# A change to a kernel

A Trainium2 kernel in raw Bass. Each change is traced through the code before it is run; then its result is given, and at the end why.

## The inputs

From the reference program:

~~~python
D_MODEL = 2048
BATCH = 1
SEQ = 256
DEPTH = 1
GDN_HEADS = 8
GDN_DK = 128
GDN_DV = 128
GDN_CONV = 5
GDN_CHUNK = 64
DIFF_HEADS = 8
DIFF_DH = 64
DIFF_DV = 2 * DIFF_DH
Q_BLOCK = 128
N_GROUPS = 4
EXPERTS_PER_GROUP = 8
N_EXPERTS = N_GROUPS * EXPERTS_PER_GROUP
TOP_K = 2
D_EXPERT = 512
MOE_TOKEN_BLOCK = 1024
EPS = 1e-6
GDN_QK = GDN_HEADS * GDN_DK
GDN_V = GDN_HEADS * GDN_DV
DIFF_QK = DIFF_HEADS * 2 * DIFF_DH
DIFF_V = DIFF_HEADS * DIFF_DV
SPLITS = [GDN_QK, GDN_QK, GDN_V, GDN_V, 2 * GDN_HEADS, 2 * GDN_HEADS,
          DIFF_QK, DIFF_QK, DIFF_V, D_MODEL, D_MODEL]
D_IN = sum(SPLITS)
kernel_name = "hybrid_gdn_diffattn_hiermoe_encoder"
F32 = jnp.float32
_drawn_inputs = setup_inputs
def setup_inputs(seed: int = 0) -> dict:
    key = jax.random.key(seed)
    ks = jax.random.split(key, 24)
    nrm = lambda k, shape, scale: jax.random.normal(k, shape, F32) * scale
    gain = lambda k, shape: 1.0 + 0.01 * jax.random.normal(k, shape, F32)
    dt = jnp.exp(jax.random.uniform(ks[5], (DEPTH, 2, GDN_HEADS), F32, math.log(1e-3), math.log(1e-1)))
    return {
        "x": nrm(ks[0], (BATCH, SEQ, D_MODEL), 1.0),
        "g_mix": gain(ks[1], (DEPTH, D_MODEL)),
        "w_in": nrm(ks[2], (DEPTH, D_MODEL, D_IN), D_MODEL ** -0.5),
        "conv_w": nrm(ks[3], (DEPTH, GDN_CONV, 2 * GDN_QK + GDN_V), GDN_CONV ** -0.5),
        "a_log": jnp.log(jax.random.uniform(ks[4], (DEPTH, 2, GDN_HEADS), F32, 1.0, 16.0)),
        "dt_bias": dt + jnp.log(-jnp.expm1(-dt)),
        "gdn_norm_w": gain(ks[6], (DEPTH, GDN_DV)),
        "diff_lambda": nrm(ks[7], (DEPTH, 4, DIFF_DH), 0.1),
        "diff_norm_w": gain(ks[8], (DEPTH, DIFF_DV)),
        "w_branch_a": nrm(ks[9], (DEPTH, GDN_V, D_MODEL), GDN_V ** -0.5),
        "w_branch_d": nrm(ks[10], (DEPTH, DIFF_V, D_MODEL), DIFF_V ** -0.5),
        "w_out": nrm(ks[11], (DEPTH, D_MODEL, D_MODEL), D_MODEL ** -0.5),
        "g_ffn": gain(ks[12], (DEPTH, D_MODEL)),
        "w_group": nrm(ks[13], (DEPTH, D_MODEL, N_GROUPS), D_MODEL ** -0.5),
        "b_group": nrm(ks[14], (DEPTH, N_GROUPS), 0.01),
        "w_router": nrm(ks[15], (DEPTH, D_MODEL, N_EXPERTS), D_MODEL ** -0.5),
        "b_router": nrm(ks[16], (DEPTH, N_EXPERTS), 0.01),
        "w_exp_gate": nrm(ks[17], (DEPTH, N_EXPERTS, D_MODEL, D_EXPERT), D_MODEL ** -0.5),
        "w_exp_up": nrm(ks[18], (DEPTH, N_EXPERTS, D_MODEL, D_EXPERT), D_MODEL ** -0.5),
        "w_exp_down": nrm(ks[19], (DEPTH, N_EXPERTS, D_EXPERT, D_MODEL), D_EXPERT ** -0.5),
        "g_final": gain(ks[20], (D_MODEL,)),
    }
def setup_inputs(seed=0):
    import zlib
    import numpy as np
    out = dict(_drawn_inputs(seed))
    spreads = {}
    factors = {'g_mix': 2.763,
     'gdn_norm_w': 3.866,
     'diff_norm_w': 5.784,
     'g_ffn': 3.082,
     'b_group': 3.436,
     'b_router': 3.916,
     'g_final': 5.763}
    for name, (base, spread) in spreads.items():
        noise = np.random.default_rng([zlib.crc32(name.encode()), seed]).standard_normal(out[name].shape)
        drawn = base * np.exp(spread * noise) if base else spread * noise
        out[name] = __import__('jax').numpy.asarray(drawn.astype(out[name].dtype))
    for name, factor in factors.items():
        out[name] = (out[name] * factor).astype(out[name].dtype)
    return out
~~~

## The kernel

This version passes the check below. Parts that the changes do not touch are left out, as marked.

~~~python
import math
from contextlib import ExitStack
import concourse.bass as bass
from concourse import mybir
F32 = mybir.dt.float32
F32R = mybir.dt.float32r
I32 = mybir.dt.int32
ALU = mybir.AluOpType
ACT = mybir.ActivationFunctionType
AX = mybir.AxisListType
P = 128
D = 2048
T = 256
TT = T // P
KC = D // P
HEADS = 8
DK = 128
CH = 64
DH = 64
NG, EPG = 4, 8
NE = NG * EPG
FE = 512
SLOTS = 64
ROUNDS = T // SLOTS
EPS = 1e-6
LAM_INIT = 0.8 - 0.6 * math.exp(-0.3 * 0)
QK = HEADS * DK
OFF_Q, OFF_K, OFF_V, OFF_Z = 0, QK, 2 * QK, 3 * QK
OFF_AB = 4 * QK
OFF_AQ = OFF_AB + 4 * HEADS
OFF_AK, OFF_AV = OFF_AQ + QK, OFF_AQ + 2 * QK
OFF_GA = OFF_AQ + 3 * QK
OFF_GD = OFF_GA + D
NB = 512
BLOCKS = [("q", OFF_Q, 0), ("k", OFF_K, 0), ("v", OFF_V, 0), ("z", OFF_Z, 0), ("z", OFF_Z + NB, 1),
# ... lines 36 to 39 left out
QKV_THERE = (3, 10)
Z_THERE = (4, 5)
MIX_FROM, GDN_AGAIN, ATT_FROM = 3, 10, 16
CONV = ("q", "k", "v")
TAPS = 5
TOKEN_MAJOR = ("z", "av")
LEVELS = 6
GDN = {"norm": (3, 2, 2), "decay": (4, 3, 1), "gram": (5, 0, 0), "first": (0, 1, 1)}
for _l in range(1, LEVELS):
    GDN[f"lt{_l}"] = (1, 1, 1) if _l <= 2 else (0, 1, 0)
    GDN[f"sub{_l}"] = (2, 0, 1) if _l < LEVELS - 1 else (1, 0, 0)
GDN |= {"uw": (1, 1, 0), "s0": (2, 0, 0), "v1": (2, 0, 0), "s1": (4, 0, 0), "v2": (2, 0, 0),
        "s2": (4, 0, 0), "v3": (2, 0, 0), "out": (6, 1, 1), "turn": (0, 1, 0)}
ATT = {"score": (10, 4, 0), "pT": (0, 1, 0), "pv": (3, 0, 0)}
ATT_END = {"norm": (2, 1, 0), "turn": (0, 1, 0)}
GDN_BATCHES = HEADS // 2
RESTS, ATT_RESTS = {"uw": 1, "out": 2}, {"norm": 4}
DIAG = 7
HT_MADE = [DIAG + 3] + [DIAG + 5 + 3 * k for k in range(7)]
HT_LOW = [DIAG + 6 + 3 * k for k in range(7)] + [DIAG + 25]
PARTS_ACT, SET_ACT = 13, 18
AB_PARTS, AB_X, G_READY, GC_READY, COLS_READY = 33, 41, 43, 50, 51
SMALL_ALL = 16 * 10
ROUTE_ACT = 15
LG_COPIED, GROUP_MAX, TOP_TWO, MASK_READY, RANK_READ, LOW_READY, ROUTE_FLAG = 3, 11, 27, 30, 35, 37, 55
FINAL_ROWS = 7
SCATTER = [(t, j) for j in range(4) for t in range(TT)]
def conv_blocks(b):
    return sum(kind in CONV for kind, _, _ in BLOCKS[:b + 1])
def chunk_of(direction, step):
    return divmod(step if direction == 0 else T // CH - 1 - step, 2)
class StageCounts:
    def __init__(self, stages):
        self.before = {}
        at = [0, 0, 0, 0]
        for key, ops in stages:
            self.before[key] = tuple(at)
            at = [a + b for a, b in zip(at, (*ops, 1))]
        self.total = tuple(at)
    def value(self, engine, key, k=0):
        return self.before[key][("dve", "act", "pool", "pe").index(engine)] + k
GDN_STAGES = [((b, s), ops) for b in range(GDN_BATCHES) for s, ops in GDN.items()]
ATT_STAGES = [((0, "score"), ATT["score"])]
# ... lines 83 to 87 left out
def stage_order():
# ... lines 89 to 93 left out
    for b in range(len(BLOCKS)):
# ... lines 95 to 110 left out
        if BLOCKS[b][0] in CONV:
            conv = [("conv", b, k) for k in range(TAPS + 1)]
    assert not gdn and not att
    return order
ORDER = stage_order()
SLOT = 4096
RING = 0
SETUP = 4096
G_E, G_LT, G_EG, G_AT, G_UT, G_T, G_TT, G_Z = 0, 512, 1024, 2048, 2560, 3072, 3584, 4096
G_XV, G_XK, G_KS, G_U, G_WT = (4608 + 1024 * i for i in range(5))
G_S = G_WT + 1024
G_KTM = G_S + 1536
G_VTM = G_KTM + 512
A_OD = 8192
A_TMP = A_OD + 2048
UNIT = 2048
UNIT_RING = 12288
QKV = UNIT_RING + 3 * UNIT
ZS = QKV + 3072
AQK = ZS + 2048
X2 = AQK + 2048
YA = AQK + 6144
YD = YA + 2048
CONST = YD + 2048
W_ROUTE = 6 * SLOT
MOE = YA
LATE = CONST + 512
SMALL = LATE + 2560
WORDS = 37520
PARTS = 2 * 4096
STAGE = 1024
STAGES = 6
R_STAGE = PARTS
R_AB = R_STAGE + STAGES * STAGE
R_WORDS = R_AB + 1024
LEAD = 6
C_IDENT, C_BEFORE, C_ONES, C_IOTA = 0, 128, 256, 384
C_TWICE = C_IOTA + 64
C_TRI = C_TWICE + 64
C_TRI64 = C_TRI + 512
C_LEVEL = C_TRI64 + 128
C_DIST = C_LEVEL + 2 * LEVELS * CH
N_CONST = C_DIST + 512
assert CONST + C_TRI == LATE and CONST + N_CONST <= SMALL
def constants():
    import numpy as np
    c = np.zeros((P, N_CONST), np.float32)
    i = np.arange(P)
    r, n = i[:, None], i[None, :]
    same = (r // CH) == (n // CH)
    c[:, C_IDENT:C_IDENT + 128] = r == n
# ... lines 162 to 181 left out
def encoder(nc, x, g_mix, w_in, conv_w, a_log, dt_bias, gdn_norm_w, diff_lambda, diff_norm_w,
# ... lines 183 to 185 left out
    with ctx:
        def sem(name):
            return ctx.enter_context(nc.semaphore(name))
        arena = ctx.enter_context(nc.sbuf_tensor("arena", [P, WORDS], F32))
        rounded = ctx.enter_context(nc.sbuf_tensor("rounded", [P, R_WORDS], F32R))
        banks = ctx.enter_context(nc.psum_tensor("banks", [P, 8, 512], F32))
        PROJ, MIX = 0, 4
        def at(off, *shape, tensor=None):
            n = math.prod(shape)
            v = (arena if tensor is None else tensor)[:, off:off + n]
            names = "abcde"[:len(shape)]
            if len(shape) > 1:
                v = v.rearrange(f"p ({' '.join(names)}) -> p {' '.join(names)}",
                                **dict(zip(names[:-1], shape[:-1])))
            return v
        def bank(i):
            return banks[:, i, :]
        def spread(ap, *shape):
            return ap.unsqueeze(len(shape)).broadcast_to([P, *shape])
# ... lines 205 to 209 left out
        before = at(CONST + C_BEFORE, 128)
# ... lines 211 to 215 left out
        def take(*shape):
            v = at(small[0], *shape)
            small[0] += math.prod(shape)
            assert small[0] <= WORDS
            return v
        def take_early(*shape):
            v = at(early[0], *shape)
            early[0] += math.prod(shape)
            assert early[0] <= SMALL
            return v
        gmix_c, gffn_c = take(KC), take(KC)
# ... lines 227 to 237 left out
        glast = take(2, 2, 2, 2)
        o_ss, o_r = take(4), take(4)
        mx, nmx, sums, rs, rl = take(4), take(4), take(4), take(4), take(2)
        od_ss, od_r = take(16), take(16)
        w_route = at(W_ROUTE, KC, NG + NE)
        x_sb = at(X2, TT, D)
        row_diag, rstd_row = at(RING, TT, P), at(RING + T, T)
        set_junk = [at(SETUP + 2048 * (t + 1), D) for t in range(TT)]
        w_ab = at(SETUP, KC, 32)
        conv_rows, gffn_rows = at(SETUP + 512, P), at(SETUP + 640, P)
        lam_in, lam_p = at(SETUP + 768, 4, 64), at(SETUP + 1024, 2, 64)
        hT = at(YA, KC, T)
        h_part = [at(4096 * i, KC, T, tensor=rounded) for i in range(2)]
        y_part = [[at(4096 * i + 2048 * br, HEADS, T, tensor=rounded) for i in range(2)] for br in range(2)]
        w_part = [[at(R_STAGE + STAGE * i + 512 * k, NB, tensor=rounded) for k in range(2)] for i in range(STAGES)]
        ab_part = [at(R_AB + 512 * i, KC, 32, tensor=rounded) for i in range(2)]
        qT, kT, vT = (at(QKV + 1024 * i, HEADS // 2, T) for i in range(3))
        zs = at(ZS, TT, QK)
        aq, ak = at(AQK, HEADS, T), at(AQK + 2048, HEADS, T)
        av = at(AQK + 4096, TT, QK)
        def gate(br, k):
            n = 4 * br + k
            return at(QKV + 1024 * n if n < 2 else 1024 * (n - 2), 4 * T)
        ya, yd = at(YA, HEADS, T), at(YD, HEADS, T)
        g_sq = at(G_KS, 2, 2, T)
        g_E, g_LT, g_AT, g_UT, g_T, g_TT, g_Z = (
            at(o, 2, 2, 2, CH) for o in (G_E, G_LT, G_AT, G_UT, G_T, G_TT, G_Z))
        g_EG, g_XV, g_XK, g_KS, g_U = (at(o, 2, 2, 2, P) for o in (G_EG, G_XV, G_XK, G_KS, G_U))
        g_WT = at(G_WT, 2, 2, 2, 2, CH)
        g_S = at(G_S, 2, 2, 3, P)
        g_k, g_v = at(G_KTM, 2, 2, P), at(G_VTM, 2, 2, P)
        g_kT = at(G_U, 2, T)
        g_o, g_osq = at(G_XV, 2, 2, P), at(G_XV + 512, 2, 2, P)
        a_od = at(A_OD, TT, HEADS, P)
        a_s = at(A_TMP, TT, 2, T)
        a_p, a_pT = at(A_TMP + 1024, TT, T), at(A_TMP + 1536, 2, TT, P)
        a_sq = at(A_OD - 2 * P, TT, P)
        h2_part = [at(4096 * i, TT, KC, P, tensor=rounded) for i in range(2)]
        h2T = at(YA, KC, T)
        pick = at(R_AB, TT, 2, SLOTS, tensor=rounded)
        y_sb = at(LATE, 4, 512)
        sq_junk, lg_T = at(LATE, 512), at(LATE + 512, T)
        g_last = at(RING, D)
        junk = [at(RING + SLOT * (1 + t), D) for t in range(TT)]
        moe_at = [MOE]
        def moe(*shape):
            v = at(moe_at[0], *shape)
            moe_at[0] += math.prod(shape)
            assert moe_at[0] <= CONST
            return v
        xe = moe(KC, 2 * SLOTS)
        g_part, u_part = moe(FE), moe(FE)
        silu_g, hid = moe(4, SLOTS), moe(4, SLOTS)
        pick_w, ws = moe(TT, 2, SLOTS), moe(T)
        rt = at(LATE + 2048, 8, TT, NE)
        logits = take(TT, NG + NE)
# ... lines 294 to 296 left out
        fit = W_ROUTE + KC * (NG + NE) + TT * NE * (1 + ROUNDS)
        assert fit <= X2
        fin_ss, ss_part = take(TT), take(TT, 4)
        over_f, over_i = take(1), take(1).bitcast(I32)
        x_in = [sem(f"x_in{t}") for t in range(TT)]
        table_in, masks_in, small_in, wab_in = sem("table_in"), sem("masks_in"), sem("small_in"), sem("wab_in")
        gmix_in = sem("gmix_in")
        set_act, set_dve, set_pe = sem("set_act"), sem("set_dve"), sem("set_pe")
        unit_in = [sem(f"unit_in{i}") for i in range(3)]
        split_h, split_l = sem("split_h"), sem("split_l")
# ... lines 307 to 327 left out
        def wait_part(eng, sems, counts, me, key, offsets=()):
            off = dict(offsets)
            for e in ("dve", "act", "pool", "pe"):
                n = counts.value(e, key, off.get(e, 0))
                if n > 0:
                    eng.wait_ge(sems[e], n)
        class Line:
            def __init__(self, eng, s):
                self.eng, self.sem, self.n = eng, s, 0
            def __call__(self, ins):
                self.n += 1
                ins.then_inc(self.sem, 1)
                self.eng.wait_ge(self.sem, self.n)
# ... lines 341 to 346 left out
        O0 = M0 + 4 * 2 * HEADS
        CHUNKS = O0 + 4 * KC
        UNITS = CHUNKS // 4
        def unit_source(n):
            c = 4 * n
            if c < M0:
                col = BLOCKS[c // KC][1]
                return wi[c % KC // 8, :, c % 8:c % 8 + 4, col:col + NB]
            if c < O0:
                k, br = divmod((c - M0) // HEADS, 2)
                return (wa, wd)[br][:, c % HEADS:c % HEADS + 4, NB * k:NB * k + NB]
            k = (c - O0) // KC
            return wo[:, c % KC:c % KC + 4, NB * k:NB * k + NB]
        def unit(n):
            return at(UNIT_RING + UNIT * (n % 3), 4, NB)
# ... lines 362 to 364 left out
        def expert_unit(s, *shape):
            return at(RING + SLOT * s, *shape)
        def expert_source(e, s):
            return (eg, eu, ed)[s // 2][e, s % 2]
        def expert_target(s):
            return expert_unit(s, 8, FE) if s < 4 else expert_unit(s, 4, D // 2)
        @block.sync
        def _(sp):
            def small_loads():
# ... lines 374 to 384 left out
                for u in range(2):
                    sp.dma_start(w_ab[:, 8 * u:8 * u + 8, :], wi[u, :, :, OFF_AB:OFF_AB + 32]).then_inc(wab_in, 16)
            sp.dma_start(at(CONST, C_TRI), const_tables[:, 0:C_TRI]).then_inc(table_in, 16)
            for t in range(TT):
# ... lines 389 to 412 left out
            def load_expert(n, e):
                for s in range(6):
                    sp.wait_ge(unit_free[s // 2], 2 * n + (s % 2 - 1))
                    sp.dma_start(expert_target(s), expert_source(e, s)).then_inc(full[s], 16)
# ... lines 417 to 434 left out
            sp.wait_ge(stored, 64)
        @block.tensor
        def _(pe):
            mm = nc.tensor.matmul
            turn = nc.tensor.transpose
            def turn_x(t, chunks):
                for c in chunks:
                    b = 2 + c // 2 if c < 12 else (c - 12) // 2 + 2
                    last = turn(bank(b)[:, (c % 2) * T + t * P:(c % 2) * T + t * P + P],
                                x_sb[:, t, 1024 * (c // 8):1024 * (c // 8) + 1024].rearrange("p (q c) -> p c q", c=8)[:, c % 8, :],
                                ident)
                return last
# ... lines 447 to 450 left out
            last.then_inc(set_pe, 1)
            pe.wait_ge(set_dve, DIAG)
            for t in range(TT):
                last = mm(bank(0)[:, t * P:(t + 1) * P], ones, row_diag[:, t, :], start=True, stop=True)
            last.then_inc(set_pe, 1)
            def turn_small():
                pe.wait_ge(small_in, SMALL_ALL)
                turn(bank(4)[:, 0:120], conv_rows[0:120, :], ident[0:120, 0:120])
                n = KC + 2
                turn(bank(4)[:, 128:128 + n], gffn_rows[0:n, :], ident[0:n, 0:n]).then_inc(set_pe, 1)
            def thrice(out, lefts, rights, first, final, **more):
                lh, ll = lefts
                rh, rl = rights
                mm(out, lh, rh, start=first, stop=False, skip_group_check=True)
                mm(out, lh, rl, start=False, stop=False, skip_group_check=True)
                return mm(out, ll, rh, start=False, stop=final, skip_group_check=True)
            def decay_and_beta():
                pe.wait_ge(set_dve, AB_PARTS)
                for t in range(TT):
                    for c in range(KC):
                        last = thrice(bank(5)[:, 32 * t:32 * t + 32], [h[:, c, t * P:(t + 1) * P] for h in h_part],
                                      [w[:, c, :] for w in ab_part], c == 0, c == KC - 1)
                last.then_inc(set_pe, 1)
            def decay_sums():
                pe.wait_ge(masks_in, 16)
                pe.wait_ge(set_dve, G_READY)
                for k in range(4):
                    for t in range(TT):
                        last = mm(bank(6)[:, (k * 2 + t) * 8:(k * 2 + t) * 8 + 8], tri[:, k, :],
                                  g_log[:, t, (k % 2) * 8:(k % 2) * 8 + 8], start=True, stop=True)
                last.then_inc(set_pe, 1)
            def by_channel(m, b0, moving, first, final):
                pe.wait_ge(split_l, m + 1)
                w = w_part[m % STAGES]
                for j in range(4):
                    last = thrice(bank(b0 + j // 2)[:, (j % 2) * T:(j % 2 + 1) * T], [p[:, j * P:(j + 1) * P] for p in w],
                                  moving, first and j % 2 == 0, final)
                last.then_inc(chunk_used, 1)
            def by_token(m, b0, stationary, first, final):
                pe.wait_ge(split_l, m + 1)
                for t in range(TT):
                    last = thrice(bank(b0 + t), [p[:, t * P:(t + 1) * P] for p in stationary], w_part[m % STAGES],
                                  first, final)
                last.then_inc(chunk_used, 1)
            def pair(b, s):
# ... lines 496 to 502 left out
                if b == 0:
                    pe.wait_ge(set_dve, HT_LOW[s])
                    if s == 2:
                        for t in range(TT):
                            last = turn_x(t, range(12, KC))
                        last.then_inc(set_pe, 1)
                for c in (2 * s, 2 * s + 1):
                    (by_token if kind in TOKEN_MAJOR else by_channel)(
                        KC * b + c, b0, [h[:, c, :] for h in h_part], c == 0, c == KC - 1)
            DHT = [(d, h, t) for d in range(2) for h in range(2) for t in range(2)]
            def mix(i, j=0, n=P):
                return bank(MIX + i)[:, P * j:P * j + n]
            def chunkwise(i, left, right):
                for n, (d, h, t) in enumerate(DHT):
                    for r in range(2):
                        rows = slice(CH * r, CH * r + CH)
                        last = mm(bank(MIX + i)[rows, CH * n:CH * n + CH], left(d, h, t)[rows], right(d, h, t)[rows],
                                  start=True, stop=True)
                return last
            def gdn_stage(b, s):
# ... lines 523 to 543 left out
                elif s == "decay":
                    if b == 0:
                        pe.wait_ge(set_dve, COLS_READY)
                    for h in range(2):
                        for t in range(2):
                            turn(mix(0, 2 * h + t), g_k[:, h, t, :], ident)
                    def log_col(d, h, t):
                        return g_log[:, t, d * 8 + heads[h]:d * 8 + heads[h] + 1]
# ... lines 552 to 683 left out
            def turn_sum(k):
                pe.wait_ge(out_dve, 2 * (k + 1))
                pe.wait_ge(turned_read, k) if k else pe.wait_ge(merge_dve, 16)
                for c in range(4):
                    for t in range(TT):
                        last = turn(bank(4 + c // 2)[:, (c % 2) * T + t * P:(c % 2) * T + t * P + P],
                                    x_sb[:, t, NB * k + c * P:NB * k + c * P + P], ident)
                last.then_inc(route_pe, 1)
            def route_logits(k):
                pe.wait_ge(turned_read, k + 1)
                pe.wait_ge(route_in, 32)
                for c in range(4 * k, 4 * k + 4):
                    last = mm(bank(6)[0:36, 0:T], w_route[:, c, :], h2T[:, c, :], start=(c == 0), stop=(c == KC - 1))
                last.then_inc(route_pe, 1)
# ... lines 698 to 719 left out
            mm(bank(1)[:, 2 * NE:3 * NE], ones, m_mask[:, 0, :], start=True, stop=False)
            mm(bank(1)[:, 2 * NE:3 * NE], ones, m_mask[:, 1, :], start=False, stop=True).then_inc(route_pe, 1)
            def turn_weights(n):
                pe.wait_ge(pick_ready, 4 * n + 4)
                pe.wait_ge(hid_ready, 2 * n + 3)
                for t in range(TT):
                    last = turn(bank(4)[:, t * P:(t + 1) * P], pick_w[:, t].rearrange("p a b -> p (a b)"), ident)
                last.then_inc(ws_turned, 1)
            def gather(n, groups, sums=None):
                pe.wait_ge(pick_ready, 4 * n + 2)
                for k in groups:
                    pe.wait_ge(gather_read, 4 * n + k + 1)
                    if k == 0 and sums is not None:
                        pe.wait_ge(added, sums + 2)
                    for c in range(4 * k, 4 * k + 4):
                        for i, (t, h2) in enumerate((t, h2) for t in range(TT) for h2 in h2_part):
                            last = mm(bank(k % 2)[:, (c % 4) * P:(c % 4 + 1) * P], h2[:, t, c, :],
                                      pick[:, t].rearrange("p a b -> p (a b)"), start=(i == 0), stop=(i == 2 * TT - 1))
                    last.then_inc(gathered, 1)
            def gate_or_up(X, e, m, halves=(0, 1)):
                pe.wait_ge(gu_copied, 2 * X + 1)
                for u in halves:
                    pe.wait_ge(full[2 * m + u], 16 * X + 16)
                    for c in range(8):
                        g = c % 2
                        last = mm(bank(2 + m)[64 * g:64 * g + 64, :],
                                  xe[:, 8 * u + c, SLOTS * e:SLOTS * e + SLOTS],
                                  expert_unit(2 * m + u, 8, FE)[:, c, :],
                                  start=(u == 0 and c < 2), stop=(u == 1 and c >= 6))
                    last.then_inc(unit_free[m], 1)
            def turn_part(X, m):
                pe.wait_ge(gu_copied, 2 * X + 2 + m)
                for f in range(4):
                    last = mm(bank(4)[:, (4 * m + f) * SLOTS:(4 * m + f + 1) * SLOTS],
                              (g_part, u_part)[m][:, f * P:(f + 1) * P], twice, start=True, stop=True)
                if m:
                    last.then_inc(gu_turned, 1)
            def down(X, halves=(0, 1)):
                pe.wait_ge(hid_ready, X + 2)
                pe.wait_ge(y_copied, 4 * X + 1)
                for u in halves:
                    pe.wait_ge(full[4 + u], 16 * X + 16)
                    for f in range(4):
                        for g in range(2):
                            last = mm(bank(5 + u)[64 * g:64 * g + 64, :], hid[:, f, :],
                                      expert_unit(4 + u, 4, D // 2)[:, f, 512 * g:512 * g + 512],
                                      start=(f == 0), stop=(f == 3))
                    last.then_inc(unit_free[2], 1)
            def scatter(n, blocks, copied=4):
                pe.wait_ge(y_copied, 8 * n + 5 + copied)
                pe.wait_ge(ws_ready, n + 1)
                for t, j in blocks:
                    q = SCATTER.index((t, j))
                    pe.wait_ge(added, 8 * n + q + 1)
                    mm(bank(0 if q % 2 else 7), ws[:, t * P:(t + 1) * P], y_sb[:, j, :],
                       start=True, stop=True).then_inc(scatter_done, 1)
# ... lines 776 to 825 left out
            PAIRS = NE // 2
# ... lines 827 to 835 left out
        def _(act):
            act_ = nc.scalar.activation
            line = Line(act, set_act)
            act.dma_start(gmix_c.rearrange("p (u c) -> p u c", u=2), g_mix[0].rearrange("(u p c) -> p u c", u=2, c=8)).then_inc(gmix_in, 16)
            act.wait_ge(set_dve, 2)
            line(act_(nlam, one_c, ACT.Sqrt))
            act.wait_ge(x_in[0], 16)
            line(act_(set_junk[0], x_sb[:, 0, :], ACT.Square, accum_out=ss[:, 0:1]))
            act.wait_ge(x_in[1], 16)
            line(act_(set_junk[0][:, 0:D // 2], x_sb[:, 1, 0:D // 2], ACT.Square, accum_out=ss_half[:, 0:1]))
            act.wait_ge(set_dve, 4)
            line(act_(rstd, ss, ACT.Sqrt, bias=eps_c[:, 0:1], scale=1.0 / D))
            fed = [0]
            def feed(upto):
                while fed[0] < min(upto, CHUNKS):
                    m = fed[0]
                    if m % 4 == 0:
                        act.wait_ge(unit_in[m // 4 % 3], 16 * (m // 12 + 1))
                    if m >= STAGES:
                        act.wait_ge(chunk_used, m - STAGES + 1)
                    act_(w_part[m % STAGES][0], unit(m // 4)[:, m % 4, :], ACT.Copy).then_inc(split_h, 1)
                    fed[0] += 1
            for k in range(8):
                act.wait_ge(set_dve, HT_MADE[k])
                line(act_(h_part[0][:, 2 * k:2 * k + 2, :], hT[:, 2 * k:2 * k + 2, :], ACT.Copy))
                feed(2 * k + 2)
            act.wait_ge(wab_in, 32)
            line(act_(ab_part[0], w_ab, ACT.Copy))
            assert line.n == PARTS_ACT
            def softplus():
                act.wait_ge(set_dve, AB_X)
                line(act_(ab_u, ab_u, ACT.Exp, scale=-1.0))
                line(act_(alog, alog, ACT.Exp))
                line(act_(lam_s, lam_s, ACT.Exp))
                line(act_(ab_u, ab_u, ACT.Ln, bias=one_c[:, 0:1]))
                line(act_(beta, bank(5)[:, 0:64].rearrange("p (t n) -> p t n", t=2)[:, :, 16:32], ACT.Sigmoid))
                assert line.n == SET_ACT
            def decay_exp():
                act.wait_ge(set_dve, GC_READY)
                line(act_(esfx, esfx, ACT.Exp))
                line(act_(begc, gc, ACT.Exp))
            gdn_line = Line(act, gdn_sem["act"])
            att_line = Line(act, att_sem["act"])
# ... lines 879 to 881 left out
            def flat(ap):
                return ap.rearrange("p a b c d -> p (a b c d)").rearrange("p (x n) -> p x n", n=512)
            def block_end(b):
# ... lines 885 to 890 left out
                else:
# ... lines 892 to 900 left out
                    elif kind == "av":
                        ins = act_(av[:, :, NB * i:NB * i + NB], src, ACT.Copy)
                    elif kind in ("aq", "ak"):
                        y = (aq if kind == "aq" else ak)[:, 4 * i:4 * i + 4, :].rearrange("p a n -> p (a n)")
# ... lines 905 to 931 left out
            def att_stage(a, s, ahead):
# ... lines 933 to 941 left out
                elif s == "pT":
                    att_line(act_(a_pT.rearrange("p a b c -> p (a b c)"), bank(MIX), ACT.Copy))
                elif s == "norm":
                    act.wait_ge(att_sem["dve"], att_count.value("dve", (a, s)))
                    att_line(act_(od_r, od_ss, ACT.Sqrt, bias=eps_c[:, 0:1], scale=1.0 / P))
                elif s == "turn":
                    att_line(act_(yd.rearrange("p a b -> p (a b)").rearrange("p (x n) -> p x n", n=512), banks_m, ACT.Copy,
                                  scale=diff_w))
            feed(LEAD)
            for what, i, s in ORDER:
                if what == "pair":
                    fed_to = KC * i + 2 * s + 2 + LEAD
                    feed(fed_to)
                elif what == "conv" and s == TAPS or what == "end" and BLOCKS[i][0] not in CONV and i < len(BLOCKS) - 1:
                    block_end(i)
                elif what == "end" and i < 2:
                    (softplus, decay_exp)[i]()
                elif what == "gdn":
                    gdn_stage(i, s, min(fed_to + 2, M0 + LEAD))
                elif what == "att":
                    att_stage(i, s, min(fed_to + 2, M0 + LEAD))
            def y_high(br):
                y = (ya, yd)[br]
                for i in range(4):
                    act_(y_part[br][0][:, 2 * i:2 * i + 2, :], y[:, 2 * i:2 * i + 2, :], ACT.Copy).then_inc(y_split_h, 1)
            act.wait_ge(chunk_used, M0)
            y_high(0)
            block_end(len(BLOCKS) - 1)
            y_high(1)
            feed(O0 + LEAD - 1)
            act.wait_ge(chunk_used, O0)
            for k in range(8):
                if k == 1:
                    feed(O0 + LEAD)
                act.wait_ge(merge_pool, k // 2 + 1)
                g = gate(0, k // 2)[:, 512 * (k % 2):512 * (k % 2) + 512].rearrange("p (a n) -> p a n", n=T)
                act_(h_part[0][:, 2 * k:2 * k + 2, :], g, ACT.Copy).then_inc(m_split_h, 1)
            rline = Line(act, route_act)
            for k in range(4):
                feed(O0 + KC * (k + 1) + 6)
                act.wait_ge(out_dve, 2 * (k + 1))
                for t in range(TT):
                    rline(act_(sq_junk, x_sb[:, t, NB * k:NB * k + NB], ACT.Square, accum_out=ss_part[:, t, k:k + 1]))
            act.wait_ge(route_dve, 1)
            rline(act_(rstd, ss, ACT.Sqrt, bias=eps_c[:, 0:1], scale=1.0 / D))
            act.wait_ge(route_dve, 2)
            for t in range(TT):
                for u in range(2):
                    rline(act_(h2_part[0][:, t, 8 * u:8 * u + 8, :], x_sb[:, t, 1024 * u:1024 * u + 1024].rearrange("p (q c) -> p c q", c=8),
                               ACT.Copy, scale=rstd[:, t:t + 1]))
            act.wait_ge(route_dve, GROUP_MAX)
            rline(act_(rt[:, 0, :, 0:NG], rt[:, 0, :, 0:NG], ACT.Exp))
            act.wait_ge(route_dve, TOP_TWO)
            rline(act_(rs1[:, 7, :], rs1[:, 7, :], ACT.Exp))
            assert rline.n == ROUTE_ACT
            def copy_part(X, m):
                act.wait_ge(unit_free[m], 2 * X + 2)
                act_((g_part, u_part)[m], bank(2 + m), ACT.Copy).then_inc(gu_copied, 1)
            def silu(X):
                act.wait_ge(gu_turned, X + 1)
                act_(silu_g.rearrange("p a b -> p (a b)"), bank(4)[:, 0:T], ACT.Silu).then_inc(silu_done, 1)
            def copy_y(X, e):
                for j in range(4):
                    if j % 2 == 0:
                        act.wait_ge(unit_free[2], 2 * X + 1 + j // 2)
                    g = j % 2
                    act_(y_sb[64 * e:64 * e + 64, j, :], bank(5 + j // 2)[64 * g:64 * g + 64, :],
                         ACT.Copy).then_inc(y_copied, 1)
            def copy_weights(n):
                act.wait_ge(ws_turned, n + 1)
                act_(ws, bank(4)[:, 0:T], ACT.Copy).then_inc(ws_ready, 1)
            def pair_in_pipeline(n):
                a, b = 2 * n, 2 * n + 1
                copy_part(a, 0)
                copy_part(a, 1)
                silu(a)
                copy_part(b, 0)
                act.wait_ge(scatter_done, 8 * n + 1)
                copy_y(a, 0)
                copy_part(b, 1)
                silu(b)
                copy_weights(n)
                copy_y(b, 1)
            def pair_alone(n):
                act.wait_ge(scatter_done, 8 * n + 1)
                for e in range(2):
                    copy_part(2 * n + e, 0)
                    copy_part(2 * n + e, 1)
                    silu(2 * n + e)
                    if e == 1:
                        copy_weights(n)
                    copy_y(2 * n + e, e)
# ... lines 1034 to 1049 left out
        def _(pool):
# ... lines 1051 to 1085 left out
            def by_pair(ap):
                return ap.rearrange("p d h t n -> p d (h t) n")
            def mask_level(b, lv):
                gdn_line(tt_(by_pair(g_UT), by_pair(g_LT), level[:, lv].unsqueeze(2).broadcast_to([P, 2, 4, CH]), ALU.mult))
            pool.wait_ge(set_dve, COLS_READY)
            for what, i, s in ORDER:
                if what == "gdn":
# ... lines 1093 to 1097 left out
        def _(dve):
            V = nc.vector
            tt_, ts_, stt_ = V.tensor_tensor, V.tensor_scalar, V.scalar_tensor_tensor
            line = Line(dve, set_dve)
            line(V.memset(one_c, 1.0))
            line(V.memset(eps_c, EPS))
            dve.wait_ge(x_in[1], 16)
            right_half = x_sb[:, 1, D // 2:D]
            line(V.tensor_tensor_reduce(out=set_junk[1][:, 0:D // 2], in0=right_half, in1=right_half,
                                        scale=1.0, scalar=0.0, op0=ALU.mult, op1=ALU.add, accum_out=ss_half[:, 1:2]))
            dve.wait_ge(set_act, 3)
            line(tt_(ss[:, 1:2], ss_half[:, 0:1], ss_half[:, 1:2], ALU.add))
            dve.wait_ge(set_act, 4)
            line(V.reciprocal(rstd, rstd))
            dve.wait_ge(table_in, 16)
            for t in range(TT):
                line(ts_(row_diag[:, t, :], ident, rstd[:, t:t + 1], None, ALU.mult))
            assert line.n == DIAG
            dve.wait_ge(set_pe, 2)
            line(V.tensor_copy(rstd_row, bank(0)[:, 0:T]))
            dve.wait_ge(gmix_in, 16)
            fed = [0]
            def feed(upto):
                while fed[0] < min(upto, CHUNKS):
                    m = fed[0]
                    high, low = w_part[m % STAGES]
                    dve.wait_ge(split_h, m + 1)
                    tt_(low, unit(m // 4)[:, m % 4, :], high.bitcast(F32), ALU.subtract).then_inc(split_l, 1)
                    fed[0] += 1
            for k in range(9):
                if k < 8:
                    if k == 6:
                        dve.wait_ge(set_pe, 3)
                    for c in (2 * k, 2 * k + 1):
                        b = 2 + c // 2 if c < 12 else (c - 12) // 2 + 2
                        line(stt_(hT[:, c, :], bank(b)[:, (c % 2) * T:(c % 2) * T + T], gmix_c[:, c:c + 1], rstd_row,
                                  ALU.mult, ALU.mult))
                    assert line.n == HT_MADE[k]
                if k:
                    dve.wait_ge(set_act, 4 + k)
                    j = slice(2 * k - 2, 2 * k)
                    line(tt_(h_part[1][:, j, :], hT[:, j, :], h_part[0][:, j, :].bitcast(F32), ALU.subtract))
                    assert line.n == HT_LOW[k - 1]
                    feed(2 * k)
            dve.wait_ge(set_act, PARTS_ACT)
            line(tt_(ab_part[1], w_ab, ab_part[0].bitcast(F32), ALU.subtract))
            assert line.n == AB_PARTS
            dve.wait_ge(small_in, SMALL_ALL)
            dve.wait_ge(set_pe, 4)
            line(V.tensor_copy(conv_c, bank(4)[:, 0:120]))
            line(V.tensor_copy(gffn_n, bank(4)[:, 128:128 + KC + 2]))
            line(tt_(lam_p, lam_in[:, 0:4:2, :], lam_in[:, 1:4:2, :], ALU.mult))
            line(V.tensor_reduce(lam_s, lam_p, AX.X, ALU.add))
            line(ts_(diff_w, diff_w, 1.0 - LAM_INIT, None, ALU.mult))
            def by_head(v):
                return v.rearrange("p d h t -> p t d h")
            def log_decay():
                dve.wait_ge(set_pe, 5)
                ab_ps = bank(5)[:, 0:64].rearrange("p (t n) -> p t n", t=2)
                line(tt_(ab_x, ab_ps[:, :, 0:16], dtb.unsqueeze(1).broadcast_to([P, TT, 16]), ALU.add))
                line(stt_(ab_u, ab_x, -1.0, ab_x, ALU.mult, ALU.max))
                line(ts_(ab_x, ab_x, 0.0, None, ALU.max))
                assert line.n == AB_X
                dve.wait_ge(set_act, SET_ACT - 1)
                line(tt_(ab_x, ab_x, ab_u, ALU.add))
                line(stt_(g_log, ab_x, -1.0, alog.unsqueeze(1).broadcast_to([P, TT, 16]), ALU.mult, ALU.mult))
                assert line.n == G_READY
                line(tt_(nlam, lam_s[:, 1:2], lam_s[:, 0:1], ALU.subtract))
                line(ts_(nlam, nlam, LAM_INIT, None, ALU.subtract))
                dve.wait_ge(set_act, SET_ACT)
                line(V.tensor_copy(by_head(bcol), beta.rearrange("p t (d h) -> p t d h", d=2)))
            def decay_columns():
                dve.wait_ge(set_pe, 6)
                for v, k in ((gc, 0), (esfx, 2)):
                    for d in range(2):
                        src = bank(6)[:, (k + d) * 16:(k + d) * 16 + 16].rearrange("p (t h) -> p t h", t=2)
                        line(V.tensor_copy(v[:, d].rearrange("p h t -> p t h"), src))
                assert line.n == GC_READY
                dve.wait_ge(set_act, SET_ACT + 2)
                line(tt_(begc, begc, bcol, ALU.mult))
                assert line.n == COLS_READY
            convs = [0]
            def conv(b, k):
# ... lines 1181 to 1205 left out
            def eight(ap):
                return ap.rearrange("p a b c d -> p (a b c) d")
            def by_pair(ap):
                return ap.rearrange("p d h t n -> p d (h t) n")
            def mats(i):
                return bank(MIX + i).rearrange("p (m n) -> p m n", n=CH)
# ... lines 1212 to 1326 left out
            for br, y in enumerate((ya, yd)):
                for i in range(4):
                    j = slice(2 * i, 2 * i + 2)
                    dve.wait_ge(y_split_h, 4 * br + i + 1)
                    tt_(y_part[br][1][:, j, :], y[:, j, :], y_part[br][0][:, j, :].bitcast(F32), ALU.subtract).then_inc(y_split_l, 1)
            def merged_low(k):
                dve.wait_ge(m_split_h, k + 1)
                j = slice(2 * k, 2 * k + 2)
                g = gate(0, k // 2)[:, 512 * (k % 2):512 * (k % 2) + 512].rearrange("p (a n) -> p a n", n=T)
                tt_(h_part[1][:, j, :], g, h_part[0][:, j, :].bitcast(F32), ALU.subtract).then_inc(m_split_l, 1)
            for k in range(4):
                for br in range(2):
# ... lines 1339 to 1351 left out
            for k in range(4):
                feed(O0 + KC * (k + 1) + LEAD)
                dve.wait_ge(x_again, 16)
                dve.wait_ge(chunk_used, O0 + KC * (k + 1))
                for t in range(TT):
                    y = x_sb[:, t, NB * k:NB * k + NB]
# ... lines 1358 to 1371 left out
            def low_part(t, u):
                dve.wait_ge(route_act, 10 + 2 * t + u)
                c = slice(8 * u, 8 * u + 8)
                rline(stt_(h2_part[1][:, t, c, :], x_sb[:, t, 1024 * u:1024 * u + 1024].rearrange("p (q c) -> p c q", c=8),
                           rstd[:, t:t + 1], h2_part[0][:, t, c, :].bitcast(F32), ALU.mult, ALU.subtract))
# ... lines 1377 to 1380 left out
            BIG = 1024.0
            def per_tile(v, n):
                return v.unsqueeze(2).broadcast_to([P, TT, n])
            def first_max(vals, n, top, hot, tmp):
                iot = iota[:, 0:n].unsqueeze(1).broadcast_to([P, TT, n])
                rline(V.tensor_reduce(top, vals, AX.X, ALU.max))
                rline(tt_(tmp, vals, per_tile(top, n), ALU.is_equal))
                rline(stt_(tmp, tmp, -BIG, iot, ALU.mult, ALU.add))
                rline(V.tensor_reduce(rs1[:, 15, :], tmp, AX.X, ALU.min))
                rline(tt_(hot, tmp, per_tile(rs1[:, 15, :], n), ALU.is_equal))
# ... lines 1391 to 1408 left out
            def on_experts(dst, src):
                for t in range(TT):
                    rline(tt_(dst[:, t].rearrange("p (g e) -> p g e", g=NG), src[:, t].unsqueeze(1).broadcast_to([P, NG, EPG]),
                              ghot[:, t, :].unsqueeze(2).broadcast_to([P, NG, EPG]), ALU.mult))
# ... lines 1413 to 1440 left out
            def picks(n):
                for t in range(TT):
                    r = m_rank[:, t, bass.ds(2 * n, 2)].unsqueeze(2).broadcast_to([P, 2, SLOTS])
                    tt_(pick[:, t], iota.unsqueeze(1).broadcast_to([P, 2, SLOTS]), r, ALU.is_equal).then_inc(pick_ready, 1)
            def weighted_picks(n):
                dve.wait_ge(pick_ready, 4 * n + 2)
                for t in range(TT):
                    w = m_weight[:, t, bass.ds(2 * n, 2)].unsqueeze(2).broadcast_to([P, 2, SLOTS])
                    tt_(pick_w[:, t], pick[:, t].bitcast(F32), w, ALU.mult).then_inc(pick_ready, 1)
            def read_gathered(n, groups):
                for k in groups:
                    dve.wait_ge(gathered, 4 * n + k + 2)
                    tt_(xe[:, 4 * k:4 * k + 4, :], bank(k % 2).rearrange("p (c n) -> p c n", c=4),
                        spread(gffn_c[:, 4 * k:4 * k + 4], 4, P), ALU.mult).then_inc(gather_read, 1)
            def hidden(X):
                dve.wait_ge(silu_done, X + 1)
                tt_(hid.rearrange("p a b -> p (a b)"), silu_g.rearrange("p a b -> p (a b)"), bank(4)[:, T:2 * T],
                    ALU.mult).then_inc(hid_ready, 1)
            def add_scattered(n):
                dve.wait_ge(added, 8 * n + 2)
                for q in range(8):
                    t, j = SCATTER[q]
                    dve.wait_ge(scatter_done, 8 * n + q + 2)
                    y = x_sb[:, t, NB * j:NB * j + NB]
                    tt_(y, y, bank(0 if q % 2 else 7), ALU.add).then_inc(added, 1)
# ... lines 1466 to 1481 left out
            def pair_alone(n):
                dve.wait_ge(gathered, 4 * n + 1)
                picks(n)
                dve.wait_ge(ws_turned, n)
                weighted_picks(n)
                read_gathered(n, range(4))
                hidden(2 * n)
                hidden(2 * n + 1)
                add_scattered(n)
            PAIRS = NE // 2
# ... lines 1492 to 1522 left out
_INS = ["x", "g_mix", "w_in", "conv_w", "a_log", "dt_bias", "gdn_norm_w", "diff_lambda", "diff_norm_w",
        "w_branch_a", "w_branch_d", "w_out", "g_ffn", "w_group", "b_group", "w_router", "b_router",
        "w_exp_gate", "w_exp_up", "w_exp_down", "g_final"]
def kernel(**inputs):
# ... lines 1527 to 1533 left out
    args = [nc.dram_tensor(name, a.shape, _mybir.dt.from_np(a.dtype), kind="ExternalInput").ap()
            for name, a in arrays.items()]
    args.append(nc.dram_tensor("out_dram", (1, T, D), F32, kind="ExternalOutput").ap())
# ... lines 1537 to 1540 left out
~~~

## The check

Each version is built for the chip and then run in the instruction-level simulator with its race detector on. The run must end, and the outputs must be finite and agree with the reference within bounds. A version can fail by a data race, a semaphore race, a deadlock, NaN or inf, wrong values, a read of memory that it has not written, or a refusal by the build. The simulator fills memory that was never written with NaN and refuses most reads of bytes that still belong to an earlier tile.

## Change 1, to the kernel above

~~~diff
--- before.py
+++ after.py
@@ -57,8 +57,8 @@
 DIAG = 7
 HT_MADE = [DIAG + 3] + [DIAG + 5 + 3 * k for k in range(7)]
 HT_LOW = [DIAG + 6 + 3 * k for k in range(7)] + [DIAG + 25]
-PARTS_ACT, SET_ACT = 13, 18
-AB_PARTS, AB_X, G_READY, GC_READY, COLS_READY = 33, 41, 43, 50, 51
+PARTS_ACT, SET_ACT = 12, 17
+AB_X, G_READY, GC_READY, COLS_READY = 40, 42, 49, 50
 SMALL_ALL = 16 * 10
 ROUTE_ACT = 15
 LG_COPIED, GROUP_MAX, TOP_TWO, MASK_READY, RANK_READ, LOW_READY, ROUTE_FLAG = 3, 11, 27, 30, 35, 37, 55
@@ -139,11 +139,11 @@
 WORDS = 37520
 PARTS = 2 * 4096
 STAGE = 1024
-STAGES = 6
+STAGES = 7
 R_STAGE = PARTS
-R_AB = R_STAGE + STAGES * STAGE
-R_WORDS = R_AB + 1024
-LEAD = 6
+R_PICK = R_STAGE + STAGES * STAGE
+R_WORDS = R_PICK + 256
+LEAD = 7
 C_IDENT, C_BEFORE, C_ONES, C_IOTA = 0, 128, 256, 384
 C_TWICE = C_IOTA + 64
 C_TRI = C_TWICE + 64
@@ -250,7 +250,6 @@
         h_part = [at(4096 * i, KC, T, tensor=rounded) for i in range(2)]
         y_part = [[at(4096 * i + 2048 * br, HEADS, T, tensor=rounded) for i in range(2)] for br in range(2)]
         w_part = [[at(R_STAGE + STAGE * i + 512 * k, NB, tensor=rounded) for k in range(2)] for i in range(STAGES)]
-        ab_part = [at(R_AB + 512 * i, KC, 32, tensor=rounded) for i in range(2)]
         qT, kT, vT = (at(QKV + 1024 * i, HEADS // 2, T) for i in range(3))
         zs = at(ZS, TT, QK)
         aq, ak = at(AQK, HEADS, T), at(AQK + 2048, HEADS, T)
@@ -274,7 +273,7 @@
         a_sq = at(A_OD - 2 * P, TT, P)
         h2_part = [at(4096 * i, TT, KC, P, tensor=rounded) for i in range(2)]
         h2T = at(YA, KC, T)
-        pick = at(R_AB, TT, 2, SLOTS, tensor=rounded)
+        pick = at(R_PICK, TT, 2, SLOTS, tensor=rounded)
         y_sb = at(LATE, 4, 512)
         sq_junk, lg_T = at(LATE, 512), at(LATE + 512, T)
         g_last = at(RING, D)
@@ -465,11 +464,11 @@
                 mm(out, lh, rl, start=False, stop=False, skip_group_check=True)
                 return mm(out, ll, rh, start=False, stop=final, skip_group_check=True)
             def decay_and_beta():
-                pe.wait_ge(set_dve, AB_PARTS)
+                pe.wait_ge(wab_in, 32)
                 for t in range(TT):
                     for c in range(KC):
-                        last = thrice(bank(5)[:, 32 * t:32 * t + 32], [h[:, c, t * P:(t + 1) * P] for h in h_part],
-                                      [w[:, c, :] for w in ab_part], c == 0, c == KC - 1)
+                        last = mm(bank(5)[:, 32 * t:32 * t + 32], hT[:, c, t * P:(t + 1) * P], w_ab[:, c, :],
+                                  start=(c == 0), stop=(c == KC - 1))
                 last.then_inc(set_pe, 1)
             def decay_sums():
                 pe.wait_ge(masks_in, 16)
@@ -859,8 +858,6 @@
                 act.wait_ge(set_dve, HT_MADE[k])
                 line(act_(h_part[0][:, 2 * k:2 * k + 2, :], hT[:, 2 * k:2 * k + 2, :], ACT.Copy))
                 feed(2 * k + 2)
-            act.wait_ge(wab_in, 32)
-            line(act_(ab_part[0], w_ab, ACT.Copy))
             assert line.n == PARTS_ACT
             def softplus():
                 act.wait_ge(set_dve, AB_X)
@@ -1139,9 +1136,6 @@
                     line(tt_(h_part[1][:, j, :], hT[:, j, :], h_part[0][:, j, :].bitcast(F32), ALU.subtract))
                     assert line.n == HT_LOW[k - 1]
                     feed(2 * k)
-            dve.wait_ge(set_act, PARTS_ACT)
-            line(tt_(ab_part[1], w_ab, ab_part[0].bitcast(F32), ALU.subtract))
-            assert line.n == AB_PARTS
             dve.wait_ge(small_in, SMALL_ALL)
             dve.wait_ge(set_pe, 4)
             line(V.tensor_copy(conv_c, bank(4)[:, 0:120]))
~~~

### Trace

1. Hunks in order.
- Constants: `PARTS_ACT, SET_ACT` 13, 18 -> 12, 17. `AB_PARTS` goes. The other `set_dve` marks on its line drop by one.
- `STAGES` 6 -> 7 and `LEAD` 6 -> 7. `R_AB` (1024 words) becomes `R_PICK` (256 words), so `rounded` changes size.
- `ab_part` views go, and `pick` moves to `R_PICK`.
- PE `decay_and_beta`: waits `wab_in` 32 instead of `set_dve` 33. It uses one fp32 matmul per chunk, on `hT` and `w_ab`, into bank 5.
- ACT: the `wab_in` wait and one `line` copy go.
- DVE: the `PARTS_ACT` wait, one `line` subtract and an assert go.

2. Do the `set_act` counts hold? Sqrt, two Squares and Sqrt give 4, and eight `h_part[0]` copies give 12, which is `PARTS_ACT`. Softplus then makes Exp 13, Exp 14, Exp 15, Ln 16 and Sigmoid 17, which is `SET_ACT`. `log_decay` waits `SET_ACT - 1` = 16, the Ln, and then 17, the Sigmoid. `decay_columns` waits 19, the second op of `decay_exp`. These agree.

3. Do the `set_dve` counts hold? The last `HT_LOW` is 7+25 = 32. Then come `conv_c` 33, `gffn_n` 34, `lam_p` 35, `lam_s` 36 and `diff_w` 37. In `log_decay`, 38, 39 and 40 reach `AB_X`, and 41 and 42 reach `G_READY`. Next are `nlam` 43 and 44 and `bcol` 45. Four copies end at 49 = `GC_READY`, and `begc` is 50 = `COLS_READY`. Every assert in the printed lines holds.

4. Space: `rounded` is 8192 + 7*1024 + 256 = 15616 words = 62464 bytes. `arena` is 37520*4 = 150080 bytes. The sum is 212544. The Trainium skill's SBUF page gives 224 KiB less 16 KiB of scratch, about 208 KiB. The two printed tensors leave about 300 bytes, so the build has room. `pick` needs 2*2*64 = 256 words, ending exactly at `R_WORDS`.

5. Who orders the new PE reads? `w_ab` is written by two DMAs adding 16 each to `wab_in`; waiting for 32 means both have landed. `hT` is written by DVE. The removed wait on 33 used to cover it; now `pe.wait_ge(set_dve, HT_LOW[s])` in `pair(0, s)` must. At s = 7 that is 32, after all sixteen `hT` writes. The place where `decay_and_beta` is called is left out. ACT runs `softplus` at the end of block 0, which suits a call after `pair(0, 7)`, but the printed lines do not prove it. This remains a possible race only.

6. Are the operands now read later overwritten? `w_ab` lies at 4096..4607, the same words as `g_Z`. Pool waits `COLS_READY` before its GDN work, which follows `set_pe` 6, hence 5. ACT passes `AB_X` in `softplus`, which follows `set_pe` 5. DVE reaches `log_decay`, which waits 5, but its place beside `conv` is left out, as is any conv scratch. `hT` at `YA` shares words with `ya` and `yd`, which are results of later stages. Nothing printed overwrites either too early.

7. Is the matmul legal? Both operands are fp32 in SBUF: `hT` [128,128] as stationary and `w_ab` [128,32] as moving, with 32 columns to bank 5. The group at t=0 ends with `stop` at c=15 before t=1's `start` clears the bank's bits, so no open sum is lost. The data written for t=0 stays.

8. Stage ring, first trips. ACT's `feed` writes `w_part[m % 7][0]`; m=7 waits `chunk_used` 1, that is chunk 0 consumed. DVE writes the low half after `split_h`, which follows that wait. PE waits `split_l` m+1. Slot reuse is therefore ordered.
Middle: after `pair(i, s)` ACT feeds to 16i+2s+9. Its last chunk, 16i+2s+8, waits `chunk_used` 16i+2s+2, exactly this pair. With six stages the need was the same. `feed(O0 + LEAD - 1)` ends with m = O0+5, which waits `chunk_used` O0-1; that comes from the branch chunks. At k==1 m = O0+6 waits O0, already awaited.

9. Last region: do all feeders follow `LEAD`? ACT's output loop has `feed(O0 + KC * (k + 1) + 6)`, with a literal 6 that the diff leaves alone. DVE's loop has `feed(O0 + KC * (k + 1) + LEAD)`, now +7. Before the change both were +6.
At k=0 ACT feeds up to O0+22 exclusive. Its last chunk is m = O0+21, so `split_h` reaches O0+22. ACT then executes `act.wait_ge(out_dve, 2)`.
At k=0 DVE feeds up to O0+23 exclusive. Its last chunk is m = O0+22, with `dve.wait_ge(split_h, O0+23)`.

10. Can anything lift `split_h` to O0+23 first? Only ACT's `feed` is shown incrementing it, and ACT's earlier call stopped at O0+7. The cap is `CHUNKS` = O0+64, so it does not trim DVE's bound at k=0. ACT's next feed is at k=1, behind the `out_dve` wait.
Can `out_dve` reach 2 first? Its increments lie in the partly omitted DVE body. That body forms `y = x_sb[:, t, NB * k:NB * k + NB]` for two t per k after `feed`, `x_again` and `chunk_used`, matching 2*(k+1). DVE is stuck in `feed` before that body. PE's `turn_sum(0)` also waits `out_dve` 2.
So DVE waits for an ACT copy while ACT waits for a DVE output sum. The question closes on a cycle, independent of timing.

11. Does the remainder change this? `pick`, the expert loops and the routing marks come after the loop and are not reached in full. The `ROUTE_ACT` count is untouched.

12. Weighing: the `hT` ordering and the conv placement are only possible faults in unseen code, while counts, space and matmul form close. The cycle at the first output block is met on every schedule: `split_h` stops at O0+22 while DVE needs O0+23, and ACT waits on `out_dve` 2. The forecast is that the run stops in a deadlock there.

Verdict before the run: it deadlocks (chance of passing: 3 in 100).

### Result

The version deadlocked.

~~~text
DeadlockException: Deadlock detected!
simulate(): machine quiescent with 10 timeline(s) still parked — deadlock:
  Core 0: DVE waits for ACT, ACT waits for DVE.
  The program has branches, so an instruction said to be still to come may never run.
  Core 0: DVE is stuck at I-13233 (TensorTensor, kernel.py:1122): split_h (Sem113) is 438 and must be >= 439. ACT I-10824 (Activation, kernel.py:855) would add 1, but comes 3 instructions after I-10819, where ACT is stuck; 41 more instructions would add to it.
  Core 0: ACT is stuck at I-10819 (Activation, kernel.py:981): out_dve (Sem133) is 0 and must be >= 2. DVE I-13236 (TensorTensor, kernel.py:1352) would add 1, but comes 2 instructions after I-13233, where DVE is stuck; 7 more instructions would add to it.
  Core 0: PE is stuck at I-7882 (EventSemaphore, just before kernel.py:688): out_dve (Sem133) is 0 and must be >= 2. DVE I-13236 (TensorTensor, kernel.py:1352) would add 1, but comes 2 instructions after I-13233, where DVE is stuck; 7 more instructions would add to it.
  Core 0: SP is stuck at I-299 (DMACopy, kernel.py:392): split_l (Sem114) is 438 and must be >= 440. DVE I-13233 (TensorTensor, kernel.py:1122) would add 1, but DVE is stuck at it; 41 more instructions would add to it.
  Core 0: PL is stuck at I-13798 (EventSemaphore, just after
~~~

## Trying a fix

Steps 9 and 10 found it. In the DVE line, split_h 438 is O0+22 and the needed 439 is O0+23, with O0 = 416; ACT and PE wait for out_dve 2. ACT's literal 6 must follow LEAD; no other printed feeder has the slip.

~~~diff
--- before.py
+++ after.py
@@ -976,5 +976,5 @@
             rline = Line(act, route_act)
             for k in range(4):
-                feed(O0 + KC * (k + 1) + 6)
+                feed(O0 + KC * (k + 1) + LEAD)
                 act.wait_ge(out_dve, 2 * (k + 1))
                 for t in range(TT):
~~~

ACT now splits chunk O0+22 before it waits for out_dve, so DVE's feed can finish. That chunk waits for chunk_used O0+16, the count the old last chunk needed with six stages, so no new cycle arises. Both feeders stop at CHUNKS for k = 3. No space changes. The main risk is a race over hT or w_ab from the left-out place of decay_and_beta, or a later fault that the deadlock hid. Chance of passing: 90 in 100.

The patched version passed the check.

The run confirms that matching ACT's bound to DVE's ends the deadlock, and no race over `hT` or `w_ab` showed; the patched version was not run on a chip. The patch cures the fault and gives up no part of the change: both output loops now run to the new `LEAD`. Lowering DVE's bound to the literal 6 would also break this cycle by the printed lines, but would keep the longer lead out of these loops; that was not tried.

## Why change 1 failed

The deciding rule comes from the code: before ACT waits for DVE's output, ACT must have fed at least as far as DVE feeds before producing it. In the passing kernel both bounds were +6, because `LEAD` was 6. A chip would hang too: the waits cannot be met on any schedule, and the Trainium skill's hang page names unsatisfiable semaphore waits as a cause.

The trace in hindsight. The forecast of the trace was right: step 9 found the unmatched bounds and step 10 closed the cycle. Step 10 inferred from left-out lines where `out_dve` is incremented; the message settles it with I-13236, which follows DVE's stuck I-13233.

Steps 5 and 6 left open the order of the `hT` reads and the reuse of setup space. The patched version keeps those reads and passes with the race detector on, so the simulator finds no race there.

To carry over. When a ring depth or lead constant changes, look for literals equal to its old value in the loops that share the ring, and compare how far producer and consumer run before each waits on the other.
